# Splitting the mixer's RMS-norm statistics into two stages, and spreading the residual and final-gain reloads over the second expert-table loop

A Trainium2 kernel in raw Bass, reviewed for correctness before it was run.

## The reference

~~~python
import math
import jax, jax.numpy as jnp
from jax import lax
import numpy as np
D_MODEL = 2048
BATCH = 1
SEQ = 256
DEPTH = 1
CHUNK = 64
EPS = 1e-6
NEG_INF = -1e30
D_MIX = D_MODEL
SSD_HEADS = 16
SSD_HEAD_DIM = (D_MIX // 2) // SSD_HEADS
D_SSD = SSD_HEADS * SSD_HEAD_DIM
SSD_GROUPS = 2
D_STATE = 128
CONV_WIDTH = 4
CONV_DIM = D_SSD + 2 * SSD_GROUPS * D_STATE
ATT_HEADS = 16
ATT_KV_HEADS = 2
ATT_HEAD_DIM = (D_MIX - D_SSD) // ATT_HEADS
D_ATT = ATT_HEADS * ATT_HEAD_DIM
D_KV = ATT_KV_HEADS * ATT_HEAD_DIM
WINDOW = 128
WINDOW_CHUNKS = WINDOW // CHUNK
IN_SPLITS = (D_SSD, D_SSD + CONV_DIM, D_SSD + CONV_DIM + SSD_HEADS,
             D_SSD + CONV_DIM + SSD_HEADS + D_ATT,
             D_SSD + CONV_DIM + SSD_HEADS + D_ATT + D_KV)
IN_PROJ_DIM = D_SSD + CONV_DIM + SSD_HEADS + D_ATT + 2 * D_KV
PEER_HEADS = 8
PEER_N_KEYS = 128
PEER_N_EXPERTS = PEER_N_KEYS * PEER_N_KEYS
PEER_QUERY_DIM = 256
PEER_HALF = PEER_QUERY_DIM // 2
PEER_TOPK = 16
PEER_TOKEN_BLOCK = 128
kernel_name = "hybrid_ssd_swa_sink_peer_block"
def rmsnorm(x, g):
    xf = x.astype(jnp.float32)
    y = xf * lax.rsqrt(jnp.mean(xf * xf, axis=-1, keepdims=True) + EPS)
    return (y * g.astype(jnp.float32)).astype(x.dtype)
def causal_depthwise_conv(u, w, b):
    c = u.shape[-1]
    y = lax.conv_general_dilated(u, w[:, None, :].astype(u.dtype), window_strides=(1,),
                                 padding=[(CONV_WIDTH - 1, 0)],
                                 dimension_numbers=("NWC", "WIO", "NWC"),
                                 feature_group_count=c)
    return y + b.astype(u.dtype)
def ssd_scan(xs, bs, cs, dt, a_log, d_skip):
    f32 = jnp.float32
    b, s = xs.shape[:2]
    nc = s // CHUNK
    r = SSD_HEADS // SSD_GROUPS
    xs, bs, cs, dt = (t.astype(f32) for t in (xs, bs, cs, dt))
    a_head = -jnp.exp(a_log.astype(f32))
    a = (dt * a_head).reshape(b, nc, CHUNK, SSD_GROUPS, r)
    a = jnp.transpose(a, (0, 3, 4, 1, 2))
    a_cs = jnp.cumsum(a, axis=-1)
    xdt = (xs * dt[..., None]).reshape(b, nc, CHUNK, SSD_GROUPS, r, SSD_HEAD_DIM)
    bc = bs.reshape(b, nc, CHUNK, SSD_GROUPS, D_STATE)
    cc = cs.reshape(b, nc, CHUNK, SSD_GROUPS, D_STATE)
    tri = jnp.tril(jnp.ones((CHUNK, CHUNK), dtype=bool))
    seg = a_cs[..., :, None] - a_cs[..., None, :]
    lmat = jnp.exp(jnp.where(tri, seg, NEG_INF))
    cb = jnp.einsum("bclgn,bcsgn->bgcls", cc, bc)
    y_diag = jnp.einsum("bgrcls,bcsgrp->bclgrp", cb[:, :, None] * lmat, xdt)
    decay_states = jnp.exp(a_cs[..., -1:] - a_cs)
    states = jnp.einsum("bclgn,bgrcl,bclgrp->bcgrpn", bc, decay_states, xdt)
    chunk_decay = jnp.exp(a_cs[..., -1])
    def step(h, inp):
        st, dec = inp
        return h * dec[..., None, None] + st, h
    h0 = jnp.zeros_like(states[:, 0])
    _, prev = lax.scan(step, h0, (jnp.moveaxis(states, 1, 0), jnp.moveaxis(chunk_decay, -1, 0)))
    prev = jnp.moveaxis(prev, 0, 1)
    y_off = jnp.einsum("bclgn,bcgrpn,bgrcl->bclgrp", cc, prev, jnp.exp(a_cs))
    y = (y_diag + y_off).reshape(b, s, SSD_HEADS, SSD_HEAD_DIM)
    return y + d_skip.astype(f32)[:, None] * xs
def swa_sink_attention(q, k, v, sinks):
    f32 = jnp.float32
    b, s = q.shape[:2]
    nc = s // CHUNK
    r = ATT_HEADS // ATT_KV_HEADS
    qc = q.astype(f32).reshape(b, nc, CHUNK, ATT_KV_HEADS, r, ATT_HEAD_DIM)
    kc = k.astype(f32).reshape(b, nc, CHUNK, ATT_KV_HEADS, ATT_HEAD_DIM)
    vc = v.astype(f32).reshape(b, nc, CHUNK, ATT_KV_HEADS, ATT_HEAD_DIM)
    pad = ((0, 0), (WINDOW_CHUNKS - 1, 0), (0, 0), (0, 0), (0, 0))
    kp = jnp.pad(kc, pad)
    vp = jnp.pad(vc, pad)
    kw = jnp.concatenate([kp[:, j:j + nc] for j in range(WINDOW_CHUNKS)], axis=2)
    vw = jnp.concatenate([vp[:, j:j + nc] for j in range(WINDOW_CHUNKS)], axis=2)
    logits = jnp.einsum("bclkrd,bcmkd->bkrclm", qc, kw) * (ATT_HEAD_DIM ** -0.5)
    key_chunk = (jnp.arange(nc)[:, None] - (WINDOW_CHUNKS - 1)
                 + jnp.arange(WINDOW_CHUNKS * CHUNK)[None, :] // CHUNK)
    logits = jnp.where((key_chunk >= 0)[:, None, :], logits, NEG_INF)
    sink = jnp.broadcast_to(sinks.astype(f32).reshape(ATT_KV_HEADS, r)[None, :, :, None, None, None],
                            logits.shape[:-1] + (1,))
    p = jax.nn.softmax(jnp.concatenate([logits, sink], axis=-1), axis=-1)[..., :-1]
    o = jnp.einsum("bkrclm,bcmkd->bclkrd", p, vw)
    return o.reshape(b, s, D_ATT)
def peer_ffn(xn, wq, keys, u_tab, v_tab):
    f32 = jnp.float32
    b, s, d = xn.shape
    t = b * s
    xf = xn.reshape(t, d)
    q = (xf @ wq).reshape(t, PEER_HEADS, 2, PEER_HALF)
    sc = jnp.einsum("thpk,hpnk->thpn", q.astype(f32), keys.astype(f32))
    s1, i1 = lax.top_k(sc[:, :, 0], PEER_TOPK)
    s2, i2 = lax.top_k(sc[:, :, 1], PEER_TOPK)
    cand = (s1[..., :, None] + s2[..., None, :]).reshape(t, PEER_HEADS, PEER_TOPK * PEER_TOPK)
    cidx = (i1[..., :, None] * PEER_N_KEYS + i2[..., None, :]).reshape(t, PEER_HEADS, PEER_TOPK * PEER_TOPK)
    top, pos = lax.top_k(cand, PEER_TOPK)
    eidx = jnp.take_along_axis(cidx, pos, axis=-1)
    gate = jax.nn.softmax(top, axis=-1).astype(xn.dtype)
    nb = t // PEER_TOKEN_BLOCK
    def block(args):
        xb, ib, gb = args
        u = jnp.take(u_tab, ib, axis=0)
        act = jax.nn.gelu(jnp.einsum("thkd,td->thk", u, xb), approximate=False)
        v = jnp.take(v_tab, ib, axis=0)
        return jnp.einsum("thk,thkd->td", gb * act, v)
    out = lax.map(block, (xf.reshape(nb, PEER_TOKEN_BLOCK, d),
                          eidx.reshape(nb, PEER_TOKEN_BLOCK, PEER_HEADS, PEER_TOPK),
                          gate.reshape(nb, PEER_TOKEN_BLOCK, PEER_HEADS, PEER_TOPK)))
    return out.reshape(b, s, d)
def setup_inputs(seed: int = 0) -> dict:
    key = jax.random.key(seed)
    ks = jax.random.split(key, 18)
    f32 = jnp.float32
    nl = DEPTH
    def nrm(k, shape, scale):
        return jax.random.normal(k, shape, f32) * scale
    def gain(k, shape):
        return 1.0 + 0.02 * jax.random.normal(k, shape, f32)
    dt0 = jnp.exp(jax.random.uniform(ks[5], (nl, SSD_HEADS), f32, math.log(1e-3), math.log(1e-1)))
    return {
        "x": nrm(ks[0], (BATCH, SEQ, D_MODEL), 1.0),
        "norm1_g": gain(ks[1], (nl, D_MODEL)),
        "w_in": nrm(ks[2], (nl, D_MODEL, IN_PROJ_DIM), D_MODEL ** -0.5),
        "conv_w": nrm(ks[3], (nl, CONV_WIDTH, CONV_DIM), CONV_WIDTH ** -0.5),
        "conv_b": nrm(ks[4], (nl, CONV_DIM), 0.02),
        "dt_bias": dt0 + jnp.log(-jnp.expm1(-dt0)),
        "a_log": jnp.log(jax.random.uniform(ks[6], (nl, SSD_HEADS), f32, 1.0, 16.0)),
        "d_skip": gain(ks[7], (nl, SSD_HEADS)),
        "ssd_norm_g": gain(ks[8], (nl, D_SSD)),
        "attn_sinks": nrm(ks[9], (nl, ATT_HEADS), 0.5),
        "attn_norm_g": gain(ks[10], (nl, D_ATT)),
        "w_out": nrm(ks[11], (nl, D_MIX, D_MODEL), D_MIX ** -0.5),
        "norm2_g": gain(ks[12], (nl, D_MODEL)),
        "peer_wq": nrm(ks[13], (nl, D_MODEL, PEER_HEADS * PEER_QUERY_DIM), D_MODEL ** -0.5),
        "peer_keys": nrm(ks[14], (nl, PEER_HEADS, 2, PEER_N_KEYS, PEER_HALF), PEER_HALF ** -0.5),
        "peer_u": nrm(ks[15], (nl, PEER_N_EXPERTS, D_MODEL), D_MODEL ** -0.5),
        "peer_v": nrm(ks[16], (nl, PEER_N_EXPERTS, D_MODEL), PEER_HEADS ** -0.5),
        "norm_f_g": gain(ks[17], (D_MODEL,)),
    }
def reference(x, norm1_g, w_in, conv_w, conv_b, dt_bias, a_log, d_skip, ssd_norm_g,
              attn_sinks, attn_norm_g, w_out, norm2_g, peer_wq, peer_keys, peer_u, peer_v,
              norm_f_g):
    b, s, _ = x.shape
    h = x
    for i in range(DEPTH):
        xn = rmsnorm(h, norm1_g[i])
        proj = xn @ w_in[i]
        z, xbc, dt_raw, q, k, v = jnp.split(proj, list(IN_SPLITS), axis=-1)
        xbc = jax.nn.silu(causal_depthwise_conv(xbc, conv_w[i], conv_b[i]))
        xs, bs, cs = jnp.split(xbc, [D_SSD, D_SSD + SSD_GROUPS * D_STATE], axis=-1)
        dt = jax.nn.softplus(dt_raw.astype(jnp.float32) + dt_bias[i].astype(jnp.float32))
        y_ssd = ssd_scan(xs.reshape(b, s, SSD_HEADS, SSD_HEAD_DIM),
                         bs.reshape(b, s, SSD_GROUPS, D_STATE),
                         cs.reshape(b, s, SSD_GROUPS, D_STATE), dt, a_log[i], d_skip[i])
        y_ssd = y_ssd.reshape(b, s, D_SSD) * jax.nn.silu(z.astype(jnp.float32))
        y_ssd = rmsnorm(y_ssd.reshape(b, s, SSD_GROUPS, D_SSD // SSD_GROUPS),
                        ssd_norm_g[i].reshape(SSD_GROUPS, D_SSD // SSD_GROUPS))
        y_ssd = y_ssd.reshape(b, s, D_SSD).astype(x.dtype)
        y_att = swa_sink_attention(q.reshape(b, s, ATT_HEADS, ATT_HEAD_DIM),
                                   k.reshape(b, s, ATT_KV_HEADS, ATT_HEAD_DIM),
                                   v.reshape(b, s, ATT_KV_HEADS, ATT_HEAD_DIM), attn_sinks[i])
        y_att = rmsnorm(y_att, attn_norm_g[i]).astype(x.dtype)
        h = h + jnp.concatenate([y_ssd, y_att], axis=-1) @ w_out[i]
        h = h + peer_ffn(rmsnorm(h, norm2_g[i]), peer_wq[i], peer_keys[i], peer_u[i], peer_v[i])
    return rmsnorm(h, norm_f_g)
_drawn_inputs = setup_inputs
def setup_inputs(seed=0):
    import zlib
    import numpy as np
    out = dict(_drawn_inputs(seed))
    spreads = {}
    factors = {'conv_b': 2.71,
     'd_skip': 18.557,
     'ssd_norm_g': 12.06,
     'attn_sinks': 8.0,
     'attn_norm_g': 11.344,
     'norm2_g': 10.62,
     'norm_f_g': 7.97}
    for name, (base, spread) in spreads.items():
        noise = np.random.default_rng([zlib.crc32(name.encode()), seed]).standard_normal(out[name].shape)
        drawn = base * np.exp(spread * noise) if base else spread * noise
        out[name] = __import__('jax').numpy.asarray(drawn.astype(out[name].dtype))
    for name, factor in factors.items():
        out[name] = (out[name] * factor).astype(out[name].dtype)
    return out
~~~

## The kernel before

This version passed the check below.

Parts that the change does not touch are left out, as marked.

~~~python
from contextlib import ExitStack
import concourse.bass as bass
from concourse import mybir
F32 = mybir.dt.float32
F32R = mybir.dt.float32r
U32 = mybir.dt.uint32
ALU = mybir.AluOpType
ACT = mybir.ActivationFunctionType
AX = mybir.AxisListType.X
ds = bass.ds
P = 128
T = 256
D = 2048
KT = D // P
TB = T // P
SSD_HEADS, HEAD_DIM, GROUPS = 16, 64, 2
D_SSD = SSD_HEADS * HEAD_DIM
SSD_TILES = D_SSD // P
CONV_W = 4
CONV_TILES = SSD_TILES + 2 * GROUPS
PEER_HEADS, TOPK, N_KEYS = 8, 16, 128
EPS = 1e-6
LOWEST = -3.0e38
BLK = T + P
N_IN = 1 + CONV_TILES + 2 + 2 * SSD_TILES
C_DT, C_CONV, C_K, C_V, C_Q = 0, 1, 1 + CONV_TILES, 2 + CONV_TILES, 3 + CONV_TILES
C_Z = C_Q + SSD_TILES
C_OUT = N_IN
C_WQ = C_OUT + KT
C_U = C_WQ + 2 * PEER_HEADS
C_V_TAB = C_U + N_KEYS
C_END = C_V_TAB + N_KEYS
ROUTE_STEPS = TB * PEER_HEADS
ROUTE_SPAN = 3
ROUTE_CHUNKS = ROUTE_SPAN * ROUTE_STEPS
TOK_GROUP = 4
GATE_CHUNKS = T // TOK_GROUP
PIECE = 1024
RING = 4
X_T, H_T, Y_T, SQ, XN = (k * KT * T for k in range(5))
_small = {}
_at = 0
for _name, _n in (("ones", P), ("tri", BLK), ("window", BLK), ("g1", KT), ("g_mix", KT), ("g2", KT),
                  ("d_skip", SSD_TILES), ("conv_w", CONV_TILES * CONV_W), ("conv_b", CONV_TILES),
                  ("dt_bias", 1), ("a_log", 1), ("sinks", 2 * SSD_TILES)):
    _small[_name] = (_at, _n)
    _at += _n
SMALL = _at
class Order:
    def __init__(self, eng, sem):
        self.eng, self.sem, self.n, self.here = eng, sem, 0, 0
    def step(self, ins):
        ins.then_inc(self.sem, 1)
        self.n = self.n + 1
# ... lines 55 to 63 left out
def build(nc, x_t, small, id_iota, w_in, w_out, w_q, keys, u_tab, v_tab, g_f, out):
    h_scratch = nc.dram_tensor("h_scratch", (P, KT * T), F32).ap()
    gelu_scratch = nc.dram_tensor("gelu_scratch", (N_KEYS, P, T), F32).ap()
    with ExitStack() as ctx:
        def sb(stack, name, cols, dt=F32):
            return stack.enter_context(nc.sbuf_tensor(name, [P, cols], dt))
        def sem(name):
            return ctx.enter_context(nc.semaphore(name))
# ... lines 72 to 91 left out
        ps = ctx.enter_context(nc.psum_tensor("ps", [P, 8, 512], F32))
# ... lines 93 to 95 left out
        UP = CONV_W - 1 + T + 1
        CONV_IN, XBC = 20480, 20480 + CONV_TILES * UP
        QZ = XBC + CONV_TILES * T
        conv_in = view(CONV_IN, CONV_TILES * UP).rearrange("p (c u) -> p c u", u=UP)
        X_TOK = H_T
        x_tok = view(X_TOK, TB * D_SSD)
        E_AT = H_T + TB * D_SSD
# ... lines 103 to 105 left out
        TAIL = QZ + KT * T
# ... lines 107 to 113 left out
        DT = SQ + SSD_HEADS * BLK
# ... lines 115 to 126 left out
        SCORES = QZ
# ... lines 128 to 137 left out
        PICKS = 2048
# ... lines 139 to 144 left out
        rstd1 = view(TAIL + 2 * BLK + 3 * T + 4 * SSD_HEADS, T)
        def sm(name, lo=0, n=None):
            at, size = _small[name]
            return side[:, at + lo:at + lo + (size if n is None else n)]
# ... lines 149 to 232 left out
        def _(sp):
            def load(c, par, src):
                for half in range(2):
                    s = 2 * par + half
                    if not (isinstance(c, int) and c < 2):
                        sp.wait_ge(lo_done, 2 * c + half - 3)
                    sp.dma_start(slot(raw, s), src[:, half * PIECE:(half + 1) * PIECE]).then_inc(raw_in[s], 16)
            def load_all(tab, first, count, extra=None):
                with sp.Fori(0, count // 2) as i:
                    for j in range(2):
# ... lines 243 to 245 left out
                if count % 2:
                    load(first + count - 1, (first + count - 1) % 2, tab[count - 1])
            sp.dma_start(side[:, 0:SMALL], small).then_inc(small_in, 16)
            def load_x(k):
                sp.dma_start(x_sb[:, k * 4 * T:(k + 1) * 4 * T], x_t[:, k * 4 * T:(k + 1) * 4 * T]).then_inc(x_in[k], 16)
            load_x(0)
            load_x(1)
            load(0, 0, w_in[0])
            load_x(2)
            load_x(3)
            load(1, 1, w_in[1])
            sp.dma_start(consts[:, :], id_iota).then_inc(consts_in, 16)
            load_all(w_in[2:N_IN], 2, N_IN - 2)
            sp.wait_ge(conv_ok, CONV_TILES)
            sp.dma_start(key_t, keys).then_inc(keys_in, 16)
            load_all(w_out, C_OUT, KT)
            load_all(w_q, C_WQ, 2 * PEER_HEADS)
            sp.wait_ge(taken, C_WQ)
            sp.dma_start(h_scratch, h_sb).then_inc(h_saved, 16)
            def save_gelu(e, par):
                sp.wait_ge(taken, C_U + 1 + e)
                sp.dma_start(gelu_scratch[e], gelu_out[par]).then_inc(gelu_saved[par], 16)
            LAG = 3
            for e in range(LAG + 1):
                load(C_U + e, (C_U + e) % 2, u_tab[e])
            with sp.Fori(0, (N_KEYS - LAG - 1) // 2) as i:
                for j in range(2):
                    e = 2 * i + j
                    save_gelu(e, (C_U + j) % 2)
                    load(C_U + LAG + 1 + e, (C_U + LAG + 1 + j) % 2, u_tab[LAG + 1 + 2 * i + j])
            def gelu_load(e, par):
                sp.dma_start(gelu_in[par], gelu_scratch[e]).then_inc(gelu_back[par], 16)
            sp.wait_ge(gate_ok, GATE_CHUNKS)
            for j in range(2):
                save_gelu(N_KEYS - LAG - 1 + j, (C_U + LAG + 1 + j) % 2)
                load(C_V_TAB + j, (C_V_TAB + j) % 2, v_tab[j])
                sp.wait_ge(gelu_saved[(C_V_TAB + j) % 2], 16)
                gelu_load(j, (C_V_TAB + j) % 2)
            for e in range(N_KEYS - LAG + 1, N_KEYS):
                save_gelu(e, (C_U + e) % 2)
            for k in range(2):
                sp.wait_ge(gelu_saved[k], 16 * (N_KEYS // 2))
            sp.wait_ge(used, 2 * C_V_TAB)
            sp.dma_start(h_back[:, :], h_scratch).then_inc(h_in, 16)
            sp.dma_start(g_last[:, :], g_f).then_inc(gf_in, 16)
            with sp.Fori(0, N_KEYS // 2 - 1) as i:
                for j in range(2):
                    par = (C_V_TAB + j) % 2
                    load(C_V_TAB + 2 + 2 * i + j, par, v_tab[2 * i + j + 2])
                    sp.wait_ge(w_ok, 2 * i + j + 1)
                    gelu_load(2 * i + j + 2, par)
            for tb in range(TB):
                for q in range(2):
                    sp.wait_ge(last_ok, 2 * tb + q + 1)
                    n = D // 2
                    sp.dma_start(out[tb * P:(tb + 1) * P, q * n:(q + 1) * n],
                                 big[:, (2 * tb + q) * n:(2 * tb + q + 1) * n]).then_inc(stored, 16)
            sp.wait_ge(stored, 16 * 2 * TB)
        @block.gpsimd
        def _(pool):
            pool.wait_ge(squared, 4)
            n, done = KT * T // 2, 0
            while n >= T:
                ins = nc.gpsimd.tensor_tensor(out=sq_sb[:, 0:n], in0=sq_sb[:, 0:n], in1=sq_sb[:, n:2 * n], op=ALU.add)
                ins.then_inc(x_summed, 1)
                n //= 2
# ... lines 312 to 322 left out
        def _(act):
            def cut_high(c, par):
                for half in range(2):
                    s = 2 * par + half
                    act.wait_ge(raw_in[s], 16 * ((c - par) // 2 + 1) if isinstance(c, int) else 8 * (c - par) + 16)
                    if not (isinstance(c, int) and c < 2):
                        act.wait_ge(used, 2 * c + half - 3)
                    nc.scalar.activation(slot(high, s), slot(raw, s), ACT.Copy).then_inc(hi_done, 1)
            def take(c, par, dst, func):
                act.wait_ge(used, 2 * c + 2)
                nc.scalar.activation(dst, ps[:, par, 0:T], func).then_inc(taken, 1)
            def root(k, v, r):
                act.wait_ge(var_ok, k + 1)
                nc.scalar.activation(r, v, ACT.Sqrt).then_inc(root_ok, 1)
# ... lines 337 to 343 left out
            for q in range(4):
                a, b = q * 4 * T, (q + 1) * 4 * T
                nc.scalar.activation(sq_sb[:, a:b], x_sb[:, a:b], ACT.Square).then_inc(squared, 1)
            cut_high(1, 1)
            root(0, rs_v[:, 0:T], rstd1)
# ... lines 349 to 381 left out
            def take_o(s):
                act.wait_ge(o_ok, s + 1)
                nc.scalar.activation(big[:, ds(Y_T + SSD_TILES * T + s * T, T)], ps[:, 6, 0:T],
                                     ACT.Copy).then_inc(o_out, 1)
            def att_step(s, j, first=False, last=False):
                cut_high(C_Z + s + 1, (C_Z + j + 1) % 2)
                if not first:
# ... lines 389 to 397 left out
                if last:
                    early_z()
                if not first:
                    take_o(s - 1)
                if not last:
                    scale_q(s + 1, 1 - j)
            def square_y(q):
                a, b = q * 4 * T, (q + 1) * 4 * T
                nc.scalar.activation(sq_sb[:, a:b], y_sb[:, a:b], ACT.Square).then_inc(squared, 1)
            z_first = view(QZ + SSD_TILES * T, (SSD_TILES - 1) * T)
            z_last = view(QZ + (2 * SSD_TILES - 1) * T, T)
# ... lines 409 to 414 left out
            att_step(0, 0, True)
            with act.Fori(0, SSD_TILES // 2 - 1) as i:
                for j in range(2):
                    att_step(1 + 2 * i + j, 1 - j)
            att_step(SSD_TILES - 1, 1, last=True)
            act.wait_ge(pn_ok, SSD_TILES)
            take_pt(SSD_TILES - 1, 1)
            act.wait_ge(taken, C_OUT)
            nc.scalar.activation(z_last, z_last, ACT.Silu).then_inc(z_ok, 1)
            take_o(SSD_TILES - 1)
            act.wait_ge(mix_ok, 1)
            square_y(0)
            act.wait_ge(o_out, SSD_TILES)
            square_y(2)
            square_y(3)
            act.wait_ge(mix_ok, 2)
            square_y(1)
            root(1, rs_v, rs_r)
            round_norm(1)
            def round_tile(m, dst, src):
                nc.scalar.activation(dst[:, ds(m * T, T)], src[:, ds(m * T, T)], ACT.Copy).then_inc(tile_hi, 1)
            def out_step(m, j):
                cut_high(C_OUT + m + 1, (C_OUT + j + 1) % 2)
                act.wait_ge(tile_ok, m + 1)
                round_tile(m, act2_hi, y_sb)
                if not (isinstance(m, int) and m < 2):
                    act.wait_ge(tile_lo, m - 1)
                nc.scalar.activation(h_sq[j], h_sb[:, ds(m * T, T)], ACT.Square).then_inc(h_squared, 1)
            for m in range(2):
                out_step(m, m)
            with act.Fori(1, KT // 2) as i:
                for j in range(2):
                    out_step(2 * i + j, j)
            cut_high(C_WQ + 1, (C_WQ + 1) % 2)
            root(2, rs_v[:, 0:T], rs_r[:, 0:T])
            def query_step(m, j):
                if not (isinstance(m, int) and m > KT - 3):
                    cut_high(C_WQ + m + 2, (C_WQ + j) % 2)
                act.wait_ge(tile_ok, KT + m + 1)
                round_tile(m, act_hi, y_sb)
            with act.Fori(0, KT // 2 - 1) as i:
                for j in range(2):
                    query_step(2 * i + j, j)
            cut_high(C_U, C_U % 2)
            for m in range(KT - 2, KT):
                query_step(m, m % 2)
            act.wait_ge(taken, C_U)
            def expert_step(c, par):
                cut_high(c + 1, 1 - par)
                if not isinstance(c, int) or c >= C_U + 2:
                    act.wait_ge(gelu_saved[par], 8 * (c - C_U - (par - C_U) % 2))
                take(c, par, gelu_out[par], ACT.Gelu)
            for j in range(2):
                expert_step(C_U + j, (C_U + j) % 2)
            with act.Fori(1, ROUTE_CHUNKS // 2) as i:
                for j in range(2):
                    expert_step(C_U + 2 * i + j, (C_U + j) % 2)
            act.wait_ge(soft_in, 1)
            nc.scalar.activation(pick[2], pick[2], ACT.Exp).then_inc(soft_exp, 1)
            act.wait_ge(h_saved, 16)
            with act.Fori(0, GATE_CHUNKS // 2) as i:
                for j in range(2):
                    g = 2 * i + j
# ... lines 478 to 486 left out
            def round_w(e, par):
                act.wait_ge(w_ok, e + 1)
                if not (isinstance(e, int) and e < 2):
                    act.wait_ge(used, 2 * (C_V_TAB + e - 2) + 2)
                nc.scalar.activation(w_hi[:, par * T:(par + 1) * T], w_full[par], ACT.Copy).then_inc(wh_ok, 1)
            expert_step(C_V_TAB - 2, C_V_TAB % 2)
# ... lines 493 to 512 left out
        def _(dve):
            own = Order(dve, dve_own)
            V = nc.vector
            def cut_low_piece(c, par, half):
                s = 2 * par + half
                dve.wait_ge(hi_done, 2 * c + half + 1)
                V.tensor_tensor(slot(low, s), slot(raw, s), slot(high, s).bitcast(F32),
                                ALU.subtract).then_inc(lo_done, 1)
            def cut_low(c, par):
                for half in range(2):
                    cut_low_piece(c, par, half)
            def newton(v, r):
                t = v
                own.step(V.reciprocal(r, r))
                own.settle()
                own.step(V.scalar_tensor_tensor(out=t, in0=r, scalar=-0.5, in1=v, op0=ALU.mult, op1=ALU.mult))
                own.settle()
                own.step(V.tensor_tensor(t, t, r, ALU.mult))
                own.settle()
                own.step(V.scalar_tensor_tensor(out=r, in0=t, scalar=1.5, in1=r, op0=ALU.add, op1=ALU.mult))
                own.settle()
            def inverse_root(k, v, r, sums):
                dve.wait_ge(summed, k + 1)
                for bank, n, at, width in sums:
                    ins = V.tensor_scalar(v[:, at:at + n], ps[:, bank, 0:n], 1.0 / width, EPS, ALU.mult, ALU.add)
                ins.then_inc(var_ok, 1)
                dve.wait_ge(root_ok, k + 1)
                newton(v, r)
            def scale_and_cut(k, scale_tile):
                def low_part(q):
                    a, b = q * 4 * T, (q + 1) * 4 * T
                    dve.wait_ge(xh_ok, 4 * k + q + 1)
                    V.tensor_tensor(act_lo[:, a:b], xn_sb[:, a:b], act_hi[:, a:b].bitcast(F32),
                                    ALU.subtract).then_inc(xl_ok, 1)
                for q in range(4):
                    for kk in range(4 * q, 4 * q + 4):
                        ins = scale_tile(kk)
                    ins.then_inc(xn_ok, 1)
                    if q:
                        low_part(q - 1)
                low_part(3)
            def take(c, par, dst, r, rows=P):
                dve.wait_ge(used, 2 * c + 2)
                V.tensor_tensor(dst, ps[0:rows, par, 0:T], r[0:rows], ALU.mult).then_inc(taken, 1)
            dve.wait_ge(small_in, 16)
            def gain_x(kk):
                if kk % 4 == 0:
                    dve.wait_ge(x_in[kk // 4], 16)
                a, b = kk * T, (kk + 1) * T
                return V.tensor_scalar(xn_sb[:, a:b], x_sb[:, a:b], sm("g1", kk, 1), None, ALU.mult)
            scale_and_cut(0, gain_x)
            cut_low(0, 0)
            V.memset(conv_in[:, :, 0:CONV_W - 1], 0.0).then_inc(pads_ok, 1)
            cut_low(1, 1)
            inverse_root(0, rs_v[:, 0:T], rstd1, [(7, T, 0, D)])
            take(0, 0, dtv[0], rstd1, rows=SSD_HEADS)
            h16 = SSD_HEADS
            dve.wait_ge(taken, 1)
            own.step(V.tensor_scalar(dtv[0], dtv[0], sm("dt_bias")[0:h16], None, ALU.add))
            own.step(V.memset(dtv[5], 1.0))
            own.settle()
            own.step(V.tensor_scalar(dtv[1], dtv[0], -1.0, None, ALU.mult))
            own.settle()
            V.tensor_tensor(dtv[1], dtv[1], dtv[0], ALU.min).then_inc(dt_neg, 1)
            dve.wait_ge(dt_exp, 2)
            own.step(V.tensor_scalar(dtv[3], dtv[2], 2.0, None, ALU.add))
            own.settle()
            own.step(V.reciprocal(dtv[3], dtv[3]))
# ... lines 581 to 584 left out
            own.settle()
            own.step(V.tensor_scalar(dtv[3], dtv[2], 1.0 / 17, None, ALU.mult))
            own.settle()
            for k in range(7, 0, -1):
# ... lines 589 to 636 left out
            dve.wait_ge(small_t, 2)
            dve.wait_ge(cbm_ok, GROUPS)
            dve.wait_ge(tok_ok, 4)
            def seg(h, p):
# ... lines 641 to 657 left out
            def y_take(h, pair, p):
# ... lines 659 to 661 left out
                V.scalar_tensor_tensor(out=big[rows, ds(Y_T + pair * T, T)], in0=big[rows, ds(XBC + pair * T, T)],
                                       scalar=side[rows, ds(_small["d_skip"][0] + pair, 1)],
                                       in1=ps[rows, 4 + p, 0:T], op0=ALU.mult, op1=ALU.add).then_inc(y_out, 1)
            def ssd_step(s, j, first=False):
                c = C_Q + s + 1
                for p in range(2):
# ... lines 668 to 683 left out
            def att_step(s, j, last=False):
# ... lines 685 to 697 left out
                own.settle()
                own.step(V.tensor_scalar(neg, mx, -1.0, None, ALU.mult))
                own.settle()
                V.tensor_tensor(four(snk), four(neg), sink2, ALU.add).then_inc(max_ok, 1)
# ... lines 702 to 716 left out
                take(c - 1, (C_Z + j) % 2, big[:, ds(QZ + (SSD_TILES + s) * T, T)], rstd1)
            def gate_y(lo, hi):
                dve.wait_ge(z_ok, 1 if lo == 0 else 2)
                dve.wait_ge(y_out, SSD_HEADS)
                y = y_sb[:, lo * T:hi * T]
                V.tensor_tensor(y, y, view(QZ + (SSD_TILES + lo) * T, (hi - lo) * T), ALU.mult).then_inc(mix_ok, 1)
            with dve.Fori(0, SSD_TILES // 2 - 1) as i:
                own.enter(i, 2 * 8)
                for j in range(2):
                    att_step(2 * i + j, j)
            own.leave(SSD_TILES // 2 - 1)
            att_step(SSD_TILES - 2, 0)
            att_step(SSD_TILES - 1, 1, last=True)
            gate_y(SSD_TILES - 1, SSD_TILES)
            half = SSD_TILES // GROUPS
            inverse_root(1, rs_v, rs_r, [(7, 2 * T, 0, D_SSD // GROUPS), (2, T, 2 * T, D - D_SSD)])
            def scale_y(kk):
                a, b, n = kk * T, (kk + 1) * T, min(kk // half, 2)
                return V.scalar_tensor_tensor(out=xn_sb[:, a:b], in0=y_sb[:, a:b], scalar=sm("g_mix", kk, 1),
                                              in1=rs_r[:, n * T:(n + 1) * T], op0=ALU.mult, op1=ALU.mult)
            scale_and_cut(1, scale_y)
            def tile_low(m, k, hi, lo):
                dve.wait_ge(tile_hi, k + 1)
                V.tensor_tensor(lo[:, ds(m * T, T)], y_sb[:, ds(m * T, T)], hi[:, ds(m * T, T)].bitcast(F32),
                                ALU.subtract).then_inc(tile_lo, 1)
            def add_square(m, p):
                dve.wait_ge(h_squared, m + 1)
                own.settle()
                own.step(V.tensor_tensor(h_sum, h_sum, h_sq[p], ALU.add))
            def out_step(m, j, first=False):
                c, par = C_OUT + m, (C_OUT + j) % 2
                cut_low(c + 1, 1 - par)
                if not first:
                    add_square(m - 1, 1 - j)
                    tile_low(m - 1, m - 1, act2_hi, act2_lo)
                dve.wait_ge(used, 2 * c + 2)
                V.tensor_tensor(h_sb[:, ds(m * T, T)], ps[:, par, 0:T], x_sb[:, ds(m * T, T)], ALU.add).then_inc(taken, 1)
                dve.wait_ge(taken, c + 1)
                V.tensor_scalar(y_sb[:, ds(m * T, T)], h_sb[:, ds(m * T, T)],
                                side[:, ds(_small["g2"][0] + m, 1)], None, ALU.mult).then_inc(tile_ok, 1)
            own.step(V.memset(h_sum, 0.0))
            out_step(0, 0, True)
            out_step(1, 1)
            with dve.Fori(1, KT // 2) as i:
                own.enter(i - 1, 2)
                for j in range(2):
                    out_step(2 * i + j, j)
            own.leave(KT // 2 - 1)
            dve.wait_ge(h_squared, KT)
            own.settle()
            V.tensor_tensor(h_sum, h_sum, h_sq[1], ALU.add).then_inc(h_summed, 1)
            tile_low(KT - 1, KT - 1, act2_hi, act2_lo)
            cut_low(C_WQ + 1, (C_WQ + 1) % 2)
            inverse_root(2, rs_v[:, 0:T], rs_r[:, 0:T], [(7, T, 0, D)])
            def score_take(m, j):
                dve.wait_ge(score_ok, m + 1)
                dst = view(SCORES, TB * 2 * PEER_HEADS * N_KEYS).rearrange("p (b m) -> p b m", b=TB)
                V.tensor_copy(dst[:, :, ds(m * N_KEYS, N_KEYS)],
                              ps[:, 2 + j, 0:TB * N_KEYS].rearrange("p (b n) -> p b n", b=TB)).then_inc(score_out, 1)
            def query_step(m, j):
                start = isinstance(m, int)
                if not (start and m < 2):
                    dve.wait_ge(score_ok, m - 1)
                take(C_WQ + m, (C_WQ + j) % 2, q_t[j], rs_r[:, 0:T])
                if not (start and m > KT - 2):
                    cut_low(C_WQ + m + 2, (C_WQ + j) % 2)
                if not (start and m == 0):
                    score_take(m - 1, 1 - j)
                y = y_sb[:, ds(m * T, T)]
                V.tensor_tensor(y, y, rs_r[:, 0:T], ALU.mult).then_inc(tile_ok, 1)
                if not (start and m == 0):
                    tile_low(m - 1, KT + m - 1, act_hi, act_lo)
            for m in range(2):
                query_step(m, m)
            with dve.Fori(1, KT // 2 - 1) as i:
                for j in range(2):
                    query_step(2 * i + j, j)
# ... lines 794 to 812 left out
            PER = 27
# ... lines 814 to 878 left out
            own.settle()
            def spread_round(i, first=False):
                for j in range(2):
                    g = 2 * i + j
                    if not (first and j == 0):
                        dve.wait_ge(gate_ok, g)
                    for t in range(TOK_GROUP):
                        at = g * TOK_GROUP + t
                        V.tensor_scalar(hot_col[:, t * P:(t + 1) * P], iota, pick_t[:, ds(at + T, 1)], None, ALU.is_equal)
                        ins = V.tensor_scalar(hot_row[:, t * P:(t + 1) * P], iota, pick_t[:, ds(at, 1)],
                                              pick_t[:, ds(at + 2 * T, 1)], ALU.is_equal, ALU.mult)
                    ins.then_inc(hot_ok, 1)
                    cut_low(C_U + ROUTE_CHUNKS + g + 1, (C_U + j + 1) % 2)
            spread_round(0, True)
            with dve.Fori(1, GATE_CHUNKS // 2) as i:
                spread_round(i)
            first = ROUTE_CHUNKS + GATE_CHUNKS
            with dve.Fori(0, (N_KEYS - first) // 2 - 1) as i:
                for j in range(2):
                    cut_low(C_U + first + 2 * i + j + 1, (C_U + j + 1) % 2)
            def weights(e, par, between):
                dve.wait_ge(gelu_back[par], 8 * (e + 2 - (par - C_V_TAB) % 2))
                own_gate = big[:, ds(e * T, T)]
                V.tensor_tensor(w_full[par], own_gate, gelu_in[par], ALU.mult).then_inc(w_ok, 1)
                between()
                dve.wait_ge(wh_ok, e + 1)
                V.tensor_tensor(w_lo[:, par * T:(par + 1) * T], w_full[par], w_hi[:, par * T:(par + 1) * T].bitcast(F32),
                                ALU.subtract).then_inc(wl_ok, 1)
            cut_low(C_V_TAB - 1, (C_V_TAB + 1) % 2)
            cut_low(C_V_TAB, C_V_TAB % 2)
            dve.wait_ge(gate_out, GATE_CHUNKS)
            weights(0, C_V_TAB % 2, lambda: None)
            def v_step(e, par):
                cut_low_piece(C_V_TAB + e, par, 0)
                weights(e, par, lambda: cut_low_piece(C_V_TAB + e, par, 1))
            with dve.Fori(0, N_KEYS // 2 - 1) as i:
                for j in range(2):
                    v_step(1 + 2 * i + j, (C_V_TAB + 1 + j) % 2)
            v_step(N_KEYS - 1, (C_END - 1) % 2)
            dve.wait_ge(gf_in, 16)
            for tb in range(TB):
                s = 16384 + 8 * tb
                dve.wait_ge(last_sq, tb + 1)
                V.tensor_scalar(big[:, s + 1:s + 2], big[:, s:s + 1], 1.0 / D, EPS, ALU.mult, ALU.add).then_inc(last_var, 1)
            for tb in range(TB):
                s = 16384 + 8 * tb
                dve.wait_ge(last_root, tb + 1)
                newton(big[:, s + 1:s + 2], big[:, s + 2:s + 3])
                for q in range(2):
                    n = D // 2
                    V.scalar_tensor_tensor(
                        out=big[:, (2 * tb + q) * n:(2 * tb + q + 1) * n].rearrange("p (b n) -> p b n", b=2),
                        in0=ps[:, 4 * tb + 2 * q:4 * tb + 2 * q + 2, :], scalar=big[:, s + 2:s + 3],
                        in1=g_last[:, q * n:(q + 1) * n].rearrange("p (b n) -> p b n", b=2),
                        op0=ALU.mult, op1=ALU.mult).then_inc(last_ok, 1)
        @block.tensor
        def _(pe):
            mm = nc.tensor.matmul
            def product(c, par, midway=None, ins_hi=None, ins_lo=None, ready=None):
                if not (isinstance(c, int) and c < 2):
                    pe.wait_ge(taken, c - 1)
                acc = ps[:, par, 0:T]
                src_hi, src_lo = (act_hi, act_lo) if ins_hi is None else (ins_hi, ins_lo)
                for half in range(2):
                    s = 2 * par + half
                    pe.wait_ge(lo_done, 2 * c + half + 1)
                    if ready:
                        pe.wait_ge(ready[0], ready[1 + half])
                    for k in range(8):
                        kk = 8 * half + k
                        a_hi, a_lo = src_hi[:, kk * T:(kk + 1) * T], src_lo[:, kk * T:(kk + 1) * T]
                        wh = high[:, s * PIECE + k * P:s * PIECE + (k + 1) * P]
# ... lines 951 to 955 left out
                    if midway and half == 0:
                        midway()
            def sum_tiles(bank, lo, tiles, src, start=True, stop=True):
                for n, t in enumerate(tiles):
                    ins = mm(ps[:, bank, lo:lo + T], sm("ones"), src[:, t * T:(t + 1) * T],
# ... lines 961 to 964 left out
            pe.wait_ge(x_summed, 4)
            sum_tiles(7, 0, [0], sq_sb).then_inc(summed, 1)
            for c in range(1, 3):
                product(c, c % 2)
# ... lines 969 to 984 left out
            pe.wait_ge(cs_ok, 1)
            pe.wait_ge(cbm_ok, GROUPS)
            h16 = SSD_HEADS
            for n, rows in enumerate((cs[:, 0:P], cs[:, T:BLK], dtv[4][:, 0:P], dtv[4][:, P:T])):
# ... lines 989 to 1002 left out
            def y_of(h, p):
# ... lines 1004 to 1008 left out
                mm(dst[:, P:T], xdt[p][:, HEAD_DIM:P], m_sb[p][:, T:BLK], start=False, stop=True,
                   skip_group_check=True).then_inc(y_ok, 1)
            def ssd_step(s, j, first=False):
                if not first:
                    for p in range(2):
# ... lines 1014 to 1040 left out
            def mix_v(s, j):
# ... lines 1042 to 1049 left out
                ins.then_inc(o_ok, 1)
            def att_step(s, j, first=False):
                if first:
                    logits(s, j)
                    product(C_Z + s, (C_Z + j) % 2)
                else:
                    turn(s - 1, 1 - j)
                    logits(s, j)
                    product(C_Z + s, (C_Z + j) % 2, lambda: (late_o(s), mix_v(s - 1, 1 - j)))
            def late_o(s):
                if not (isinstance(s, int) and s < 2):
                    pe.wait_ge(o_out, s - 1)
            att_step(0, 0, True)
            att_step(1, 1)
            with pe.Fori(1, SSD_TILES // 2) as i:
                for j in range(2):
                    att_step(2 * i + j, j)
            turn(SSD_TILES - 1, 1)
            late_o(SSD_TILES)
            mix_v(SSD_TILES - 1, 1)
            half = SSD_TILES // GROUPS
            pe.wait_ge(squared, 5)
            sum_tiles(7, 0, range(half), sq_sb)
            pe.wait_ge(squared, 6)
            sum_tiles(2, 0, range(2 * half, 3 * half), sq_sb, stop=False)
            pe.wait_ge(squared, 7)
            sum_tiles(2, 0, range(3 * half, KT), sq_sb, start=False)
            pe.wait_ge(squared, 8)
            sum_tiles(7, T, range(half, 2 * half), sq_sb).then_inc(summed, 1)
            product(C_OUT, C_OUT % 2, ready=(xl_ok, 6, 8))
            product(C_OUT + 1, (C_OUT + 1) % 2)
            with pe.Fori(1, KT // 2) as i:
                for j in range(2):
                    product(C_OUT + 2 * i + j, (C_OUT + j) % 2)
            query = dict(ins_hi=act2_hi, ins_lo=act2_lo)
            product(C_WQ, C_WQ % 2, ready=(tile_lo, KT // 2, KT), **query)
            pe.wait_ge(h_summed, 1)
            sum_tiles(7, 0, [0], h_sum).then_inc(summed, 1)
            pe.wait_ge(keys_in, 16)
            def scores(m, j):
                pe.wait_ge(taken, C_WQ + 1 + m)
                if not (isinstance(m, int) and m < 2):
                    pe.wait_ge(score_out, m - 1)
                for tb in range(TB):
# ... lines 1094 to 1096 left out
            for j in range(2):
                product(C_WQ + 1 + j, (C_WQ + 1 + j) % 2, **query)
                scores(j, j)
            with pe.Fori(1, PEER_HEADS - 1) as i:
                for j in range(2):
                    product(C_WQ + 1 + 2 * i + j, (C_WQ + 1 + j) % 2, **query)
# ... lines 1103 to 1107 left out
            product(C_U + 1, (C_U + 1) % 2)
            with pe.Fori(1, ROUTE_CHUNKS // 2) as i:
                for j in range(2):
                    product(C_U + 2 * i + j, (C_U + j) % 2)
# ... lines 1112 to 1115 left out
            ins.then_inc(picks_tr, 1)
            def gate_round(i, first=False):
                for j in range(2):
                    g = 2 * i + j
# ... lines 1120 to 1131 left out
            with pe.Fori(0, (N_KEYS - first) // 2) as i:
                for j in range(2):
                    product(C_U + first + 2 * i + j, (C_U + j) % 2)
            pe.wait_ge(taken, C_V_TAB)
            pe.wait_ge(gate_out, GATE_CHUNKS)
            def row_products(par, hf, tb, start=False, stop=False):
# ... lines 1138 to 1149 left out
                return ins
            def expert_rows(e, par, start=False):
                c = C_V_TAB + e
                pe.wait_ge(wl_ok, e + 1)
                for hf in range(2):
                    pe.wait_ge(lo_done, 2 * c + hf + 1)
                    for tb in range(TB):
                        ins = row_products(par, hf, tb, start=start)
                    ins.then_inc(used, 1)
            for j in range(2):
                expert_rows(j, (C_V_TAB + j) % 2, start=(j == 0))
            with pe.Fori(1, N_KEYS // 2 - 1) as i:
                for j in range(2):
                    expert_rows(2 * i + j, (C_V_TAB + j) % 2)
            expert_rows(N_KEYS - 2, (C_END - 2) % 2)
            pe.wait_ge(h_in, 16)
            e, par = N_KEYS - 1, (C_END - 1) % 2
            pe.wait_ge(wl_ok, N_KEYS)
            pe.wait_ge(lo_done, 2 * C_END)
            for tb in range(TB):
                for k in range(KT):
                    mm(ps[:, 4 * tb + k // 4, (k % 4) * P:(k % 4 + 1) * P],
                       h_back[:, k * T + tb * P:k * T + (tb + 1) * P], ident, start=False, stop=False,
                       skip_group_check=True)
                for hf in range(2):
                    ins = row_products(par, hf, tb, stop=True)
                ins.then_inc(sum_ok, 1)
def kernel(x, norm1_g, w_in, conv_w, conv_b, dt_bias, a_log, d_skip, ssd_norm_g, attn_sinks, attn_norm_g,
           w_out, norm2_g, peer_wq, peer_keys, peer_u, peer_v, norm_f_g):
    import numpy as np
    import concourse.bacc as bacc
    from concourse.bass_utils import run_bass_kernel_spmd
    f32 = np.float32
    arr = lambda a: np.asarray(a)
    conv_dim = CONV_TILES * P
    kv = 2 * HEAD_DIM
    o_z, o_xbc = 0, D_SSD
    o_dt = o_xbc + conv_dim
    o_q = o_dt + SSD_HEADS
    o_k = o_q + D - D_SSD
    o_v = o_k + kv
    heads = np.arange(SSD_HEADS).reshape(2, SSD_TILES).T.ravel()
    att = (heads[:, None] * HEAD_DIM + np.arange(HEAD_DIM)).ravel()
    def chunks(w):
        return np.ascontiguousarray(w.reshape(KT, P, -1, P).transpose(2, 1, 0, 3)).reshape(-1, P, D)
# ... lines 1195 to 1236 left out
    for name in arrays:
        arrays[name] = np.ascontiguousarray(arrays[name])
        args.append(nc.dram_tensor(name, arrays[name].shape, F32, kind="ExternalInput").ap())
    args.append(nc.dram_tensor("out", (T, D), F32, kind="ExternalOutput").ap())
# ... lines 1241 to 1244 left out
~~~

## The change

The change removes two serial waits. The first SSD group's inverse root is computed as soon as its own sum of squares is ready, so its four tiles can be scaled before the second group and the attention half are summed. The second group's sum moves to PSUM bank 3, so TensorE need not write the bank that VectorE is reading. The reload of the saved residual becomes four DMAs and the final gain two, each placed between early trips of the second expert-table loop, so table loads no longer queue behind them.

~~~diff
--- before.py
+++ after.py
@@ -35,8 +35,9 @@
 ROUTE_CHUNKS = ROUTE_SPAN * ROUTE_STEPS
 TOK_GROUP = 4
 GATE_CHUNKS = T // TOK_GROUP
 PIECE = 1024
+H_PARTS = 4
 RING = 4
 X_T, H_T, Y_T, SQ, XN = (k * KT * T for k in range(5))
 _small = {}
 _at = 0
@@ -285,16 +286,24 @@
                 save_gelu(e, (C_U + e) % 2)
             for k in range(2):
                 sp.wait_ge(gelu_saved[k], 16 * (N_KEYS // 2))
             sp.wait_ge(used, 2 * C_V_TAB)
-            sp.dma_start(h_back[:, :], h_scratch).then_inc(h_in, 16)
-            sp.dma_start(g_last[:, :], g_f).then_inc(gf_in, 16)
-            with sp.Fori(0, N_KEYS // 2 - 1) as i:
-                for j in range(2):
-                    par = (C_V_TAB + j) % 2
-                    load(C_V_TAB + 2 + 2 * i + j, par, v_tab[2 * i + j + 2])
-                    sp.wait_ge(w_ok, 2 * i + j + 1)
-                    gelu_load(2 * i + j + 2, par)
+            def second_table(first, end):
+                with sp.Fori(first, end) as i:
+                    for j in range(2):
+                        par = (C_V_TAB + j) % 2
+                        load(C_V_TAB + 2 + 2 * i + j, par, v_tab[2 * i + j + 2])
+                        sp.wait_ge(w_ok, 2 * i + j + 1)
+                        gelu_load(2 * i + j + 2, par)
+            for q in range(H_PARTS + 2):
+                second_table(q, q + 1)
+                if q < H_PARTS:
+                    n = KT * T // H_PARTS
+                    sp.dma_start(h_back[:, q * n:(q + 1) * n], h_scratch[:, q * n:(q + 1) * n]).then_inc(h_in, 16)
+                else:
+                    a, b = (q - H_PARTS) * D // 2, (q - H_PARTS + 1) * D // 2
+                    sp.dma_start(g_last[:, a:b], g_f[:, a:b]).then_inc(gf_in, 16)
+            second_table(H_PARTS + 2, N_KEYS // 2 - 1)
             for tb in range(TB):
                 for q in range(2):
                     sp.wait_ge(last_ok, 2 * tb + q + 1)
                     n = D // 2
@@ -428,9 +437,10 @@
             square_y(2)
             square_y(3)
             act.wait_ge(mix_ok, 2)
             square_y(1)
-            root(1, rs_v, rs_r)
+            root(1, rs_v[:, 0:T], rs_r[:, 0:T])
+            root(2, rs_v[:, T:], rs_r[:, T:])
             round_norm(1)
             def round_tile(m, dst, src):
                 nc.scalar.activation(dst[:, ds(m * T, T)], src[:, ds(m * T, T)], ACT.Copy).then_inc(tile_hi, 1)
             def out_step(m, j):
@@ -445,9 +455,9 @@
             with act.Fori(1, KT // 2) as i:
                 for j in range(2):
                     out_step(2 * i + j, j)
             cut_high(C_WQ + 1, (C_WQ + 1) % 2)
-            root(2, rs_v[:, 0:T], rs_r[:, 0:T])
+            root(3, rs_v[:, 0:T], rs_r[:, 0:T])
             def query_step(m, j):
                 if not (isinstance(m, int) and m > KT - 3):
                     cut_high(C_WQ + m + 2, (C_WQ + j) % 2)
                 act.wait_ge(tile_ok, KT + m + 1)
@@ -537,9 +547,9 @@
                     ins = V.tensor_scalar(v[:, at:at + n], ps[:, bank, 0:n], 1.0 / width, EPS, ALU.mult, ALU.add)
                 ins.then_inc(var_ok, 1)
                 dve.wait_ge(root_ok, k + 1)
                 newton(v, r)
-            def scale_and_cut(k, scale_tile):
+            def scale_and_cut(k, scale_tile, after_first=None):
                 def low_part(q):
                     a, b = q * 4 * T, (q + 1) * 4 * T
                     dve.wait_ge(xh_ok, 4 * k + q + 1)
                     V.tensor_tensor(act_lo[:, a:b], xn_sb[:, a:b], act_hi[:, a:b].bitcast(F32),
@@ -549,8 +559,10 @@
                         ins = scale_tile(kk)
                     ins.then_inc(xn_ok, 1)
                     if q:
                         low_part(q - 1)
+                    elif after_first:
+                        after_first()
                 low_part(3)
             def take(c, par, dst, r, rows=P):
                 dve.wait_ge(used, 2 * c + 2)
                 V.tensor_tensor(dst, ps[0:rows, par, 0:T], r[0:rows], ALU.mult).then_inc(taken, 1)
@@ -728,14 +740,15 @@
             att_step(SSD_TILES - 2, 0)
             att_step(SSD_TILES - 1, 1, last=True)
             gate_y(SSD_TILES - 1, SSD_TILES)
             half = SSD_TILES // GROUPS
-            inverse_root(1, rs_v, rs_r, [(7, 2 * T, 0, D_SSD // GROUPS), (2, T, 2 * T, D - D_SSD)])
             def scale_y(kk):
                 a, b, n = kk * T, (kk + 1) * T, min(kk // half, 2)
                 return V.scalar_tensor_tensor(out=xn_sb[:, a:b], in0=y_sb[:, a:b], scalar=sm("g_mix", kk, 1),
                                               in1=rs_r[:, n * T:(n + 1) * T], op0=ALU.mult, op1=ALU.mult)
-            scale_and_cut(1, scale_y)
+            inverse_root(1, rs_v[:, 0:T], rs_r[:, 0:T], [(7, T, 0, D_SSD // GROUPS)])
+            scale_and_cut(1, scale_y, lambda: inverse_root(
+                2, rs_v[:, T:], rs_r[:, T:], [(3, T, 0, D_SSD // GROUPS), (2, T, T, D - D_SSD)]))
             def tile_low(m, k, hi, lo):
                 dve.wait_ge(tile_hi, k + 1)
                 V.tensor_tensor(lo[:, ds(m * T, T)], y_sb[:, ds(m * T, T)], hi[:, ds(m * T, T)].bitcast(F32),
                                 ALU.subtract).then_inc(tile_lo, 1)
@@ -766,9 +779,9 @@
             own.settle()
             V.tensor_tensor(h_sum, h_sum, h_sq[1], ALU.add).then_inc(h_summed, 1)
             tile_low(KT - 1, KT - 1, act2_hi, act2_lo)
             cut_low(C_WQ + 1, (C_WQ + 1) % 2)
-            inverse_root(2, rs_v[:, 0:T], rs_r[:, 0:T], [(7, T, 0, D)])
+            inverse_root(3, rs_v[:, 0:T], rs_r[:, 0:T], [(7, T, 0, D)])
             def score_take(m, j):
                 dve.wait_ge(score_ok, m + 1)
                 dst = view(SCORES, TB * 2 * PEER_HEADS * N_KEYS).rearrange("p (b m) -> p b m", b=TB)
                 V.tensor_copy(dst[:, :, ds(m * N_KEYS, N_KEYS)],
@@ -914,9 +927,9 @@
             with dve.Fori(0, N_KEYS // 2 - 1) as i:
                 for j in range(2):
                     v_step(1 + 2 * i + j, (C_V_TAB + 1 + j) % 2)
             v_step(N_KEYS - 1, (C_END - 1) % 2)
-            dve.wait_ge(gf_in, 16)
+            dve.wait_ge(gf_in, 16 * 2)
             for tb in range(TB):
                 s = 16384 + 8 * tb
                 dve.wait_ge(last_sq, tb + 1)
                 V.tensor_scalar(big[:, s + 1:s + 2], big[:, s:s + 1], 1.0 / D, EPS, ALU.mult, ALU.add).then_inc(last_var, 1)
@@ -1068,15 +1081,15 @@
             late_o(SSD_TILES)
             mix_v(SSD_TILES - 1, 1)
             half = SSD_TILES // GROUPS
             pe.wait_ge(squared, 5)
-            sum_tiles(7, 0, range(half), sq_sb)
+            sum_tiles(7, 0, range(half), sq_sb).then_inc(summed, 1)
             pe.wait_ge(squared, 6)
             sum_tiles(2, 0, range(2 * half, 3 * half), sq_sb, stop=False)
             pe.wait_ge(squared, 7)
             sum_tiles(2, 0, range(3 * half, KT), sq_sb, start=False)
             pe.wait_ge(squared, 8)
-            sum_tiles(7, T, range(half, 2 * half), sq_sb).then_inc(summed, 1)
+            sum_tiles(3, 0, range(half, 2 * half), sq_sb).then_inc(summed, 1)
             product(C_OUT, C_OUT % 2, ready=(xl_ok, 6, 8))
             product(C_OUT + 1, (C_OUT + 1) % 2)
             with pe.Fori(1, KT // 2) as i:
                 for j in range(2):
@@ -1161,9 +1174,9 @@
             with pe.Fori(1, N_KEYS // 2 - 1) as i:
                 for j in range(2):
                     expert_rows(2 * i + j, (C_V_TAB + j) % 2)
             expert_rows(N_KEYS - 2, (C_END - 2) % 2)
-            pe.wait_ge(h_in, 16)
+            pe.wait_ge(h_in, 16 * H_PARTS)
             e, par = N_KEYS - 1, (C_END - 1) % 2
             pe.wait_ge(wl_ok, N_KEYS)
             pe.wait_ge(lo_done, 2 * C_END)
             for tb in range(TB):
~~~

## The check

The check is the build for the chip, then a run in the instruction-level simulator with its race detector on. The run must end, and the outputs must be finite and agree with the reference within bounds. The ways it can end:

A. it passes
B. a data race: two accesses to the same memory (SBUF, PSUM or DRAM) that nothing orders, a PSUM bank conflict among them
C. a semaphore race: a wait that different increments can meet, or an increment or clear that is not ordered with a wait and can change what the wait sees
D. deadlock or hang: instructions wait on each other for ever, whether the build finds the cycle, the simulator stops, or the run times out
E. NaN or inf turns up in an output or on the way
F. wrong values: finite, but they differ from the reference by more than the check allows
G. a read of memory that was never written or still holds another tile's data, or an access out of bounds
H. the build refuses the kernel: no space, an operand or instruction that the hardware rules do not allow, or a check of the builder such as low-precision accumulation
I. the chip stops the program with an error

## The review, before the run

**Norm semaphores.** `summed` was 1 (input), 2 (mixer), 3 (`h_sum`). It is now 1, 2 after `sum_tiles(7, 0, range(half), sq_sb)`, 3 after the bank 3 sum, and 4 for `h_sum`. `inverse_root(k)` waits for `k + 1`, with k = 0, 1, 2, 3. `root(k)` waits for `var_ok` at `k + 1`, and ScalarE calls 0 to 3 in the same order. Both later calls were renumbered to 3.

**Deadlock in the new interleave.** ScalarE finishes all four `square_y` calls before `root(1)`, so `squared` reaches 8 independently of the norm. VectorE runs `inverse_root(1)`, four `scale_y` tiles, then `inverse_root(2)`. ScalarE runs `root(1)`, `root(2)`, then `round_norm(1)`. `low_part(0)` waits for `xh_ok`, but only after `inverse_root(2)`, so no cycle forms. `product(C_OUT, ..., ready=(xl_ok, 6, 8))` still sees 5 to 8 in order.

**PSUM.**
- VectorE may read bank 7 while TensorE writes banks 2 and 3, which are different banks.
- Bank 3 last served attention at the latest. Softmax, transpose and evacuation must all precede the last `mix_v`, and the sum comes after that in TensorE order. Bank 2 was already reused on the same argument.
- `scores` reuses banks 2 and 3 only after `pe.wait_ge(taken, C_WQ + 1 + m)`, long after VectorE's read.
- Each sum starts with `start=True`.

**Indices.** With `half = 4`, group 0 goes to columns 0:T of `rs_v`. Inside `rs_v[:, T:]`, bank 3 goes to offset 0 (group 1) and bank 2 to offset T (attention). `min(kk // half, 2)` selects these, and the widths are unchanged.

**Earlier writes.** `xn_sb` tiles 0 to 3 are now written after `summed >= 2` and `root_ok >= 2`. `root(1)` follows all squares and `mix_ok` 2, so the y tiles are complete. XN begins at 16384, where SQ ends, so TensorE's remaining reads of `sq_sb` are not touched. Attention's TensorE reads precede the first sum. `act_hi` and `act_lo` were last read by the z products, also earlier in TensorE order.

**Same-engine order.** `newton` ends in `own.settle()`, so `scale_y` reads a finished `rs_r[:, 0:T]`. `Order` counts its steps in Python, so the four extra steps shift later waits consistently. `root(2)` writes `rs_r[:, T:]`, disjoint from the part VectorE has just read.

**Reloads.**
- Trips are i = 0..5 one at a time, then 6..62: the same 63 trips as `N_KEYS // 2 - 1`. Each expression still works with a one-trip loop.
- `h_back` takes four pieces of 1024 columns, covering 4096. `g_last` takes 0:1024 and 1024:2048.
- The waits are `16 * H_PARTS` = 64 and `16 * 2` = 32, each the full total. The Trainium skill's DMA page warns about partial counts on a semaphore shared by DMAs in flight; neither wait is partial.
- `sp.wait_ge(used, 2 * C_V_TAB)` still precedes all six DMAs. The destinations were already reserved from that point, so later loading adds no overlap.
- The last residual piece is issued after i = 3, whose last wait is `w_ok` 8. TensorE waits for `h_in` after expert 126, and VectorE for `gf_in` after the last `v_step`, so neither can block the loop.
- `h_scratch` was written long before, and ScalarE's `h_saved` wait reaches SP through the later `taken` and `used` counts.

**Numerics.** The summands, widths and Newton step are the same.

**Least trust.** The placement of `rs_v` and `rs_r` is in omitted lines. Their first third is now written while TensorE may still read `sq_sb` tiles 4 to 15. An alias with those tiles would be a new race. The TAIL offsets (`2 * BLK` equals `3 * T`) make a home outside SQ plausible, and an alias with tiles 0 to 3 would still be ordered.

A 86%, B 6%, C 2%, D 2%, E 0.5%, F 1.5%, G 0.5%, H 1%, I 0.5%

Forecast: A.

## The result

The version passed the check.

## Which parts matter

Each of these was run through the same check:

- the change without its part at lines 770 to 918 (from `inverse_root(2, rs_v[:, 0:T], rs_r[:, 0:T], [(7, T, 0, D)])`) of the kernel before: failed with a data race ("PsumBankConflict: PSUM bank conflict (core 0): DVE READ(ps) and the earlier PE WRITE(ps) both use PSUM bank 7, partitions 0-31, and nothing orders them: the earlier instruction is PE instruction #2524 and engine DVE is only synchronized with PE instructions through #2475. Two engines may not access one 2048-byte PSUM bank within the same 32-partition quadrant at the same time, reads included and whether or not their bytes overlap (here partitions 0-127 on PE and 0-127 on DVE): the bank is one single-ported RAM per partition and the hardware does not arbi")
- the change without its part at lines 1072 to 1165 (from `sum_tiles(7, 0, range(half), sq_sb)`) of the kernel before: deadlocked ("DeadlockException: Deadlock detected! / simulate(): machine quiescent with 57 timeline(s) still parked — deadlock: /   core 0 I-2345: parked on SemWait { wait: SyncWait { sync_type: semaphore, id: 116, ant_name: Some("summed"), wait_mode: sem_ge_imm, wait_value: Some(3), wait_reg: None }, receive_overhead_ns: 7 }")

## Why

The change holds because every `summed`, `var_ok` and `root_ok` count was renumbered together on the engines that use them. The second group's sum was also moved out of the bank that VectorE now reads early.

**The `summed` count.** Before the change, TensorE raised it to 1 (input), 2 (mixer) and 3 (`h_sum`). Now the mixer raises it twice. `sum_tiles(7, 0, range(half), sq_sb).then_inc(summed, 1)` gives 2 and `sum_tiles(3, 0, range(half, 2 * half), sq_sb).then_inc(summed, 1)` gives 3, so the `h_sum` sum gives 4. `inverse_root(k)` waits on `dve.wait_ge(summed, k + 1)`, and the last call now has k = 3.

The first run with a part left out shows the slip. Leaving that part out restores `inverse_root(2, ...)` for `h_sum`, so VectorE waits for 3, a value the bank 3 sum already reached. VectorE then reads bank 7 with nothing ordering it after `sum_tiles(7, 0, [0], h_sum)`. The tool reports a DVE read and a PE write that "both use PSUM bank 7", with nothing ordering them.

**The two-stage wait.** On VectorE, the code order is `inverse_root(1)`, four `scale_y` tiles, `inverse_root(2)` through `after_first()`, and only then `low_part(0)`, which raises `xl_ok`. On TensorE, the mixer sums come first, then `product(C_OUT, C_OUT % 2, ready=(xl_ok, 6, 8))`, and much later the `h_sum` sum.

The second run removes one of the two mixer increments. `summed` then stops at 2. VectorE, at `inverse_root(2)`, waits for 3. The next increment belongs to TensorE's `h_sum` sum, behind `product(C_OUT, ...)`. That product waits for `xl_ok` 6, which VectorE raises only after `inverse_root(2)`. The tool's park on `summed` with `wait_value: Some(3)` matches this wait, though it does not name the engine.

**ScalarE order.** `root(1)` and `root(2)` both precede `round_norm(1)`. If `round_norm(1)` came first and waited for all four `xn_ok` quarters, it would need tiles that VectorE scales only after `root_ok` reaches 3. That would be a cycle (not run; the body of `round_norm` is left out).

**Bank 3.** VectorE may read bank 7 once `summed` is 2, while TensorE is still summing. The remaining sums go to banks 2 and 3, so the engines stay in different banks. Keeping the new increments but leaving the second group at column T of bank 7 should raise the same kind of conflict as the first run (not run). The second run undoes the bank move as well, but it also leaves out the early increment, so VectorE reads bank 7 only after both bank 7 sums and that conflict could not arise there.

**Split reloads.** Four residual pieces each add 16 to `h_in`, and TensorE waits for `16 * H_PARTS` = 64. Two gain pieces add 32 to `gf_in`, and VectorE waits for `16 * 2`. The Trainium skill's page "DMA: Bandwidth & Descriptors" says that when DMAs in flight share a semaphore, a count short of the total does not tell which bytes have landed. Both waits are for the total.

The loops run six single trips and then 57, which makes the former 63. The fourth residual piece follows trip i = 3, whose last wait is `w_ok` 8. TensorE needs `h_in` only after `expert_rows(N_KEYS - 2, ...)`.

**Not settled.** The first left-out part also held the `gf_in` total and the second the `h_in` total. Both runs fit an earlier failure, so neither shows what a short count there would do (not run). Leaving out the SyncE part or the ScalarE part was not run. The addresses of `rs_v` and `rs_r`, and the earlier use of bank 3, lie in omitted lines. For those, only the clean pass with the race detector on speaks.

## On a chip

The pass does not show that the split norm or the spread reloads save any time on a chip; nothing shown measures that. The Trainium skill's page "PSUM — Partial Sum Buffer" says the hardware does not arbitrate same-bank, same-quadrant accesses, so on a chip too the bank 7 and bank 3 reads rest on the `summed` waits in the code.

## The review in hindsight

The forecast was right. The deciding step was recounting `summed` as 1, 2, 3 and 4 and matching each value to `inverse_root(k)`'s `k + 1`, with "Both later calls were renumbered to 3". Both runs with a part left out broke that chain: one through the consumer's number, the other through a missing increment.

The review also gave the reason for the bank move: VectorE may read bank 7 while TensorE writes banks 2 and 3. It checked both reload waits against their full totals.

There is one small gap. The claim "so no cycle forms" was argued from VectorE's and ScalarE's order. It did not say that TensorE's mixer sums come before its first wait on the new `xl_ok` values, in `product(C_OUT, ..., ready=(xl_ok, 6, 8))`. That order is printed and it holds. In the second run the next `summed` increment stood behind that same wait, and this closed the cycle.

The least-trusted place, an overlap of `rs_v` or `rs_r` with `sq_sb`, depended on omitted lines and was marked as such. The pass showed no race there.

## What to carry to other kernels

When one stage that signals a counting semaphore becomes two, recount every later wait on it. A consumer left at the old number can pass early and race, and a missing increment can park a waiter for ever. Before splitting a sum so that one part is read early, check that the producer's remaining writes go to another PSUM bank or quadrant, or wait for the reader, and that each increment the reader waits for comes, in the producer's order, before any wait that depends on the reader having got past it. When one DMA becomes several on one semaphore, raise the wait to the full total.
